# A change to a kernel

A Trainium2 kernel in Tile. Each change is traced through the code before it is run; then its result is given, and at the end why.

## The inputs

From the reference program:

~~~python
D_MODEL = 1024
BATCH = 1
SEQ = 1024
DEPTH = 2
N_HEADS = 8
N_KV_HEADS = 2
HEAD_DIM = 64
ATTN_WIDTH = N_HEADS * HEAD_DIM
KV_WIDTH = N_KV_HEADS * HEAD_DIM
WINDOW = 128
ROT_DIM = HEAD_DIM // 4
ROPE_THETA = 500000.0
HGRN_HEADS = 4
HGRN_HEAD_DIM = 128
HGRN_WIDTH = HGRN_HEADS * HGRN_HEAD_DIM
CHUNK = 64
NORM_EPS = 1e-6
MASK_VALUE = -1e30
SPLITS = (ATTN_WIDTH, KV_WIDTH, KV_WIDTH, ATTN_WIDTH,
          HGRN_WIDTH, HGRN_WIDTH, HGRN_WIDTH, HGRN_WIDTH,
          D_MODEL, D_MODEL)
IN_WIDTH = 2 * ATTN_WIDTH + 2 * KV_WIDTH + 4 * HGRN_WIDTH + 2 * D_MODEL
kernel_name = 'hybrid_swa_sink_hgrn2_gated_merge'
_drawn_inputs = setup_inputs
def setup_inputs(seed: int = 0) -> dict:
    key = jax.random.key(seed)
    ks = jax.random.split(key, 12)
    f32 = jnp.float32
    x = jax.random.normal(ks[0], (BATCH, SEQ, D_MODEL), f32)
    offsets = jax.random.randint(ks[1], (BATCH, 1), 0, 1024, dtype=jnp.int32)
    positions = (jnp.arange(SEQ, dtype=jnp.int32)[None, :] + offsets).astype(jnp.int32)
    norm_w = 1.0 + 0.02 * jax.random.normal(ks[2], (DEPTH, D_MODEL), f32)
    w_in = jax.random.normal(ks[3], (DEPTH, D_MODEL, IN_WIDTH), f32) * D_MODEL ** -0.5
    attn_sinks = 0.5 * jax.random.normal(ks[4], (DEPTH, N_HEADS), f32)
    hgrn_norm_w = 1.0 + 0.02 * jax.random.normal(ks[5], (DEPTH, HGRN_HEAD_DIM), f32)
    w_up_attn = jax.random.normal(ks[6], (DEPTH, ATTN_WIDTH, D_MODEL), f32) * ATTN_WIDTH ** -0.5
    w_up_hgrn = jax.random.normal(ks[7], (DEPTH, HGRN_WIDTH, D_MODEL), f32) * HGRN_WIDTH ** -0.5
    w_out = jax.random.normal(ks[8], (DEPTH, D_MODEL, D_MODEL), f32) * D_MODEL ** -0.5
    lb_logits = 0.1 * jax.random.normal(ks[9], (DEPTH, HGRN_WIDTH), f32)
    final_norm_w = 1.0 + 0.02 * jax.random.normal(ks[10], (D_MODEL,), f32)
    return {'x': x, 'positions': positions, 'norm_w': norm_w, 'w_in': w_in,
            'attn_sinks': attn_sinks, 'hgrn_norm_w': hgrn_norm_w, 'w_up_attn': w_up_attn,
            'w_up_hgrn': w_up_hgrn, 'w_out': w_out, 'lb_logits': lb_logits,
            'final_norm_w': final_norm_w}
def setup_inputs(seed=0):
    import zlib
    import numpy as np
    out = dict(_drawn_inputs(seed))
    spreads = {}
    factors = {'norm_w': 4.126,
     'attn_sinks': 27.08,
     'hgrn_norm_w': 6.191,
     'lb_logits': 8.0,
     'final_norm_w': 8.545}
    for name, (base, spread) in spreads.items():
        noise = np.random.default_rng([zlib.crc32(name.encode()), seed]).standard_normal(out[name].shape)
        drawn = base * np.exp(spread * noise) if base else spread * noise
        out[name] = __import__('jax').numpy.asarray(drawn.astype(out[name].dtype))
    for name, factor in factors.items():
        out[name] = (out[name] * factor).astype(out[name].dtype)
    return out
~~~

## The kernel

This version passes the check below.

~~~python
import math
from contextlib import ExitStack
import numpy as np
import concourse.bass as bass
import concourse.tile as tile
from concourse import mybir
from concourse._compat import with_exitstack
F32 = mybir.dt.float32
F32R = mybir.dt.float32r
I32 = mybir.dt.int32
AF = mybir.ActivationFunctionType
ALU = mybir.AluOpType
AX = mybir.AxisListType
P = 128
T = 1024
D = 1024
DEPTH = 2
NB = T // P
KT = D // P
NH = 8
HD = 64
NHG = 4
EPS = 1e-6
THETA = 500000.0
HALF = 8
IN_W = 5376
OQ, OKV, OZ, OQH, OF, OI, OG, OGA, OGH = 0, 512, 768, 1280, 1792, 2304, 2816, 3328, 4352
NLOW = 5
NSLOT = 36
@with_exitstack
def trunk_kernel(ctx, tc, x, positions, norm_w, w_in, attn_sinks, hgrn_norm_w, w_up_attn,
                 w_up_hgrn, w_out, lb_logits, final_norm_w, c_ident, c_band, c_diag, c_lev,
                 c_freq, out):
    nc = tc.nc
    V, S, G, PE = nc.vector, nc.scalar, nc.gpsimd, nc.tensor
    cp = ctx.enter_context(tc.tile_pool(name="cp", bufs=1))
    wp = ctx.enter_context(tc.tile_pool(name="wp", bufs=2))
    sp = ctx.enter_context(tc.tile_pool(name="sp", bufs=NSLOT))
    ap_ = ctx.enter_context(tc.tile_pool(name="ap", bufs=2))
    st = ctx.enter_context(tc.tile_pool(name="st", bufs=4))
    dp = ctx.enter_context(tc.tile_pool(name="dp", bufs=1, space=bass.MemoryType.DRAM))
    pj = ctx.enter_context(tc.tile_pool(name="pj", bufs=3, space=bass.MemoryType.PSUM))
    ps = ctx.enter_context(tc.tile_pool(name="ps", bufs=5, space=bass.MemoryType.PSUM))
    def slot(shape, name, dt=F32):
        return sp.tile(shape, dt, tag="slot", name=name)
    def bank(shape, name):
        return ps.tile(shape, F32, tag="bank", name=name)
    def bcast_row(row, nm, eng):
        t = slot([P, D], nm)
        eng.dma_start(t, row.rearrange("(o d) -> o d", o=1).broadcast_to([P, D]))
        return t
    xns = []
    wraws = {}
    for b in range(NB):
        xn = slot([P, D], f"x_{b}")
        nc.sync.dma_start(xn, x[0, b * P:(b + 1) * P])
        xns.append(xn)
        if b == 0:
            wb = bcast_row(norm_w[0], "nw_0", nc.sync)
            ident = cp.tile([P, P], F32, name="ident")
            nc.sync.dma_start(ident, c_ident)
        if b % 2:
            raw = wp.tile([P, KT, P], F32, tag="wraw", name=f"wr_z0_{b // 2}")
            c0 = OZ + (b // 2) * P
            nc.sync.dma_start(raw, w_in[0][:, c0:c0 + P].rearrange("(k p) c -> p k c", p=P))
            wraws[b // 2] = raw
    xd = dp.tile([T, D], F32, name="xd")
    def rsqrt(ssum, n, scale, nm):
        ms = st.tile([P, n], F32, tag=f"ms{n}", name=f"ms_{nm}")
        V.tensor_scalar(out=ms, in0=ssum, scalar1=scale, scalar2=EPS, op0=ALU.mult, op1=ALU.add)
        yi = st.tile([P, n], I32, tag=f"yi{n}", name=f"yi_{nm}")
        V.tensor_scalar(out=yi, in0=ms.bitcast(I32), scalar1=1, scalar2=None, op0=ALU.logical_shift_right)
        y = st.tile([P, n], F32, tag=f"y{n}", name=f"y_{nm}")
        V.tensor_scalar(out=y.bitcast(I32), in0=yi, scalar1=-1.0, scalar2=float(0x5F3759DF),
                        op0=ALU.mult, op1=ALU.add)
        t = st.tile([P, n], F32, tag=f"yt{n}", name=f"yt_{nm}")
        for _ in range(3):
            V.tensor_tensor(out=t, in0=y, in1=y, op=ALU.mult)
            V.scalar_tensor_tensor(out=t, in0=t, scalar=-0.5, in1=ms, op0=ALU.mult, op1=ALU.mult)
            V.scalar_tensor_tensor(out=y, in0=t, scalar=1.5, in1=y, op0=ALU.add, op1=ALU.mult)
        return y
    def split_w(raw, nm, k=KT):
        hi = wp.tile([P, k, P], F32R, tag="whi", name=f"whi_{nm}")
        lo = wp.tile([P, k, P], F32R, tag="wlo", name=f"wlo_{nm}")
        S.copy(hi, raw)
        V.tensor_tensor(out=lo, in0=raw, in1=hi.bitcast(F32), op=ALU.subtract)
        return hi, lo
    def chunk(w, c0, nm, k=KT):
        raw = wp.tile([P, k, P], F32, tag="wraw", name=f"wr_{nm}")
        nc.sync.dma_start(raw, w[:, c0:c0 + P].rearrange("(k p) c -> p k c", p=P))
        return split_w(raw, nm, k)
    def proj3(acc, terms):
        n = len(terms)
        for i, (lh, ll, rh, rl) in enumerate(terms):
            PE.matmul(acc, lhsT=ll, rhs=rh, start=i == 0, stop=False)
            PE.matmul(acc, lhsT=lh, rhs=rl, start=False, stop=False)
            PE.matmul(acc, lhsT=lh, rhs=rh, start=False, stop=i == n - 1)
    class HT:
        def __init__(self, nm):
            self.hi = [[slot([P, 2, 512], f"hh_{nm}_{a}_{j}", F32R) for j in range(KT // 2)] for a in range(2)]
            self.lo = [[slot([P, 2, 512], f"hl_{nm}_{a}_{j}", F32R) for j in range(KT // 2)] for a in range(2)]
        def half(self, a, k):
            return self.hi[a][k // 2][:, k % 2], self.lo[a][k // 2][:, k % 2]
        def block(self, b, k):
            a, o = b // 4, (b % 4) * P
            h, l = self.half(a, k)
            return h[:, o:o + P], l[:, o:o + P]
    def norm_scale(xn, wb, nm, dst, pool=True):
        ss = st.tile([P, 1], F32, tag="ss1", name=f"ss_{nm}")
        jk = ap_.tile([P, D], F32, tag="junk", name=f"jk_{nm}", bufs=1)
        S.activation(jk, xn, AF.Square, accum_out=ss)
        r = rsqrt(ss, 1, 1.0 / D, nm)
        if pool:
            G.tensor_tensor(out=dst, in0=xn, in1=wb, op=ALU.mult)
            V.tensor_scalar(out=dst, in0=dst, scalar1=r, scalar2=None, op0=ALU.mult)
        else:
            V.scalar_tensor_tensor(out=dst, in0=xn, scalar=r, in1=wb, op0=ALU.mult, op1=ALU.mult)
    def norm_block(xn, wb, hT, b, nm, pool=True):
        xs = slot([P, D], f"xs_{nm}")
        norm_scale(xn, wb, nm, xs, pool)
        a, o = b // 4, (b % 4) * P
        for g in range(2):
            tp = bank([P, 4, P], f"tp_{nm}_{g}")
            for j in range(4):
                k = 4 * g + j
                PE.transpose(tp[:, j], xs[:, k * P:(k + 1) * P], ident)
            for j in range(2):
                kp = 2 * g + j
                hi = hT.hi[a][kp][:, :, o:o + P]
                S.copy(hi, tp[:, 2 * j:2 * j + 2])
                V.tensor_tensor(out=hT.lo[a][kp][:, :, o:o + P], in0=tp[:, 2 * j:2 * j + 2],
                                in1=hi.bitcast(F32), op=ALU.subtract)
    def projA(w, c0, hT, nm, use, raw=None, first=False):
        wh, wl = chunk(w, c0, nm) if raw is None else split_w(raw, nm)
        for a, o, n in ([(0, 0, 256), (0, 256, 256), (1, 0, 512)] if first else [(0, 0, 512), (1, 0, 512)]):
            acc = pj.tile([P, n], F32, tag="pj", name=f"pj_{nm}_{a}_{o}")
            terms = []
            for k in range(KT):
                h, l = hT.half(a, k)
                terms.append((wh[:, k], wl[:, k], h[:, o:o + n], l[:, o:o + n]))
            proj3(acc, terms)
            use(a, slice(o, o + n), slice(a * 512 + o, a * 512 + o + n), acc)
    def split_rows(w, c0, n, nm):
        g = 1024 // n
        res = {}
        for k in range(0, KT, g):
            raw = wp.tile([P, g, n], F32, tag="wraw", name=f"wr_{nm}_{k}")
            nc.sync.dma_start(raw, w[k * P:(k + g) * P, c0:c0 + n].rearrange("(k p) c -> p k c", p=P))
            hi = slot([P, g, n], f"wh_{nm}_{k}", F32R)
            lo = slot([P, g, n], f"wl_{nm}_{k}", F32R)
            S.copy(hi, raw)
            V.tensor_tensor(out=lo, in0=raw, in1=hi.bitcast(F32), op=ALU.subtract)
            for j in range(g):
                res[k + j] = (hi[:, j], lo[:, j])
        return res
    hT = HT("0")
    for b in range(NB):
        norm_block(xns[b], wb, hT, b, f"n0_{b}", b % 2 == 1)
    band = cp.tile([P, 2 * P], F32, name="band")
    nc.sync.dma_start(band, c_band)
    mdiag = cp.tile([P, 32], F32, name="mdiag")
    nc.sync.dma_start(mdiag, c_diag)
    mlev = cp.tile([P, NLOW, 32], I32, name="mlev")
    nc.sync.dma_start(mlev, c_lev)
    freq = cp.tile([P, HALF], F32, name="freq")
    nc.sync.dma_start(freq, c_freq)
    posi = cp.tile([P, NB], I32, name="posi")
    nc.sync.dma_start(posi, positions.rearrange("o (b p) -> p (o b)", p=P))
    sink = cp.tile([P, DEPTH, NH], F32, name="sink")
    nc.sync.dma_start(sink, attn_sinks.rearrange("(o l) h -> o l h", o=1).broadcast_to([P, DEPTH, NH]))
    hnw = cp.tile([P, DEPTH], F32, name="hnw")
    nc.sync.dma_start(hnw, hgrn_norm_w.rearrange("l p -> p l"))
    lbl = cp.tile([P, DEPTH, NHG], F32, name="lbl")
    nc.sync.dma_start(lbl, lb_logits.rearrange("l (h p) -> p l h", p=P))
    lbm = cp.tile([P, NHG], F32, name="lbm")
    V.tensor_tensor(out=lbm, in0=lbl[:, 0], in1=lbl[:, 1], op=ALU.max)
    lbe = cp.tile([P, DEPTH, NHG], F32, name="lbe")
    for l in range(DEPTH):
        V.tensor_tensor(out=lbe[:, l], in0=lbl[:, l], in1=lbm, op=ALU.subtract)
    S.activation(lbe, lbe, AF.Exp)
    lbs = cp.tile([P, NHG], F32, name="lbs")
    V.tensor_tensor(out=lbs, in0=lbe[:, 0], in1=lbe[:, 1], op=ALU.add)
    V.reciprocal(lbs, lbs)
    lsm = cp.tile([P, DEPTH, NHG], F32, name="lsm")
    for l in range(DEPTH):
        V.tensor_tensor(out=lsm[:, l], in0=lbe[:, l], in1=lbs, op=ALU.mult)
    lb = cp.tile([P, DEPTH, NHG], F32, name="lb")
    V.tensor_tensor(out=lb[:, 0], in0=lsm[:, 0], in1=lsm[:, 0], op=ALU.subtract)
    lbc = cp.tile([P, NHG], F32, name="lbc")
    V.tensor_tensor(out=lbc, in0=lsm[:, 0], in1=lsm[:, 1], op=ALU.add)
    V.tensor_tensor(out=lb[:, 1], in0=lbc, in1=lsm[:, 0], op=ALU.subtract)
    oml = cp.tile([P, DEPTH, NHG], F32, name="oml")
    V.tensor_scalar(out=oml, in0=lb, scalar1=-1.0, scalar2=1.0, op0=ALU.mult, op1=ALU.add)
    posf = cp.tile([P, NB], F32, name="posf")
    V.tensor_copy(posf, posi)
    ang = cp.tile([P, NB, HALF], F32, name="ang")
    for b in range(NB):
        V.tensor_scalar(out=ang[:, b], in0=freq, scalar1=posf[:, b:b + 1], scalar2=None, op0=ALU.mult)
    nrn = cp.tile([P, NB, HALF], F32, name="nrn")
    big = 1.5 * 2.0 ** 23
    V.tensor_scalar(out=nrn, in0=ang, scalar1=1.0 / (2.0 * math.pi), scalar2=None, op0=ALU.mult)
    V.tensor_scalar(out=nrn, in0=nrn, scalar1=big, scalar2=None, op0=ALU.add)
    V.tensor_scalar(out=nrn, in0=nrn, scalar1=-big, scalar2=None, op0=ALU.add)
    rest = 2.0 * math.pi
    for bits in (2, 8, 8, 24):
        if bits == 24:
            c = float(np.float32(rest))
        else:
            e = math.floor(math.log2(rest))
            q = 2.0 ** (e - (7 if bits == 8 else 7))
            c = math.floor(rest / q) * q
        V.scalar_tensor_tensor(out=ang, in0=nrn, scalar=-c, in1=ang, op0=ALU.mult, op1=ALU.add)
        rest -= c
    V.tensor_scalar(out=ang, in0=ang, scalar1=3.1415925, scalar2=-3.1415925, op0=ALU.min, op1=ALU.max)
    cosd = cp.tile([P, NB, 2, HALF], F32, name="cosd")
    sind = cp.tile([P, NB, 2, HALF], F32, name="sind")
    S.activation(sind[:, :, 1], ang, AF.Sin)
    S.activation(nrn, ang, AF.Sin, scale=0.5)
    V.tensor_scalar(out=sind[:, :, 0], in0=sind[:, :, 1], scalar1=-1.0, scalar2=None, op0=ALU.mult)
    V.tensor_tensor(out=nrn, in0=nrn, in1=nrn, op=ALU.mult)
    for j in range(2):
        V.tensor_scalar(out=cosd[:, :, j], in0=nrn, scalar1=-2.0, scalar2=1.0, op0=ALU.mult, op1=ALU.add)
    scTs = []
    for j in range(2):
        t = cp.tile([P, NB, P], F32, name=f"scT{j}")
        G.memset(t, 0.0)
        scTs.append(t)
    for L in range(DEPTH):
        wi = w_in[L]
        zs = [[slot([P, 2, 512], f"z_{L}_{a}_{j}") for j in range(2)] for a in range(2)]
        for j in range(4):
            def use_z(a, o, t, acc, j=j):
                S.activation(zs[a][j // 2][:, j % 2, o], acc, AF.Silu)
            projA(wi, OZ + j * P, hT, f"z{L}_{j}", use_z, raw=wraws[j] if L == 0 else None, first=L == 0)
        wq = split_rows(wi, OQ, 512, f"q{L}")
        wkv = split_rows(wi, OKV, 256, f"kv{L}")
        prev = None
        for b in range(NB):
            nm = f"{L}_{b}"
            accq = pj.tile([P, 512], F32, tag="pj", name=f"pq_{nm}")
            acck = pj.tile([P, 256], F32, tag="pj", name=f"pk_{nm}")
            hb = [hT.block(b, k) for k in range(KT)]
            proj3(accq, [hb[k] + wq[k] for k in range(KT)])
            proj3(acck, [hb[k] + wkv[k] for k in range(KT)])
            qk = ap_.tile([P, 12, HD], F32, tag="qk", name=f"qk_{nm}")
            S.activation(qk[:, 0:8], accq.rearrange("p (h d) -> p h d", h=8), AF.Copy, scale=HD ** -0.5)
            for r in range(2):
                V.tensor_copy(qk[:, 8:12].rearrange("p (g r) d -> p g r d", g=2)[:, :, r],
                              acck[:, 0:128].rearrange("p (g d) -> p g d", g=2))
            vv = ap_.tile([P, 2, HD], F32, tag="vv", name=f"vv_{nm}", bufs=3)
            V.tensor_copy(vv, acck[:, 128:256].rearrange("p (g d) -> p g d", g=2))
            t1 = ap_.tile([P, 12, 16], F32, tag="t1", name=f"t1_{nm}")
            t2 = ap_.tile([P, 12, 16], F32, tag="t2", name=f"t2_{nm}")
            cb = cosd[:, b].rearrange("p j f -> p (j f)").unsqueeze(1).broadcast_to([P, 12, 16])
            G.tensor_tensor(out=t1, in0=qk[:, :, 0:16], in1=cb, op=ALU.mult)
            for j in range(2):
                sb = sind[:, b, j].unsqueeze(1).broadcast_to([P, 12, HALF])
                G.tensor_tensor(out=t2[:, :, j * 8:j * 8 + 8], in0=qk[:, :, 8 - j * 8:16 - j * 8], in1=sb,
                                op=ALU.mult)
            G.tensor_tensor(out=qk[:, :, 0:16], in0=t1, in1=t2, op=ALU.add)
            qT = ap_.tile([P, 4, P], F32, tag="qT", name=f"qT_{nm}")
            kT = ap_.tile([P, 2, P], F32, tag="kT", name=f"kT_{nm}", bufs=3)
            tp = bank([P, 4, P], f"tq_{nm}")
            for j in range(4):
                PE.transpose(tp[:, j], qk[:, 2 * j:2 * j + 2].rearrange("p h d -> p (h d)"), ident)
            S.copy(qT, tp)
            tp = bank([P, 2, P], f"tk_{nm}")
            for j in range(2):
                PE.transpose(tp[:, j], qk[:, 8 + 2 * j:10 + 2 * j].rearrange("p h d -> p (h d)"), ident)
            V.tensor_copy(kT, tp)
            parts = [0, 1] if b else [1]
            k0 = 0 if b else P
            mx = st.tile([P, NH], F32, tag="mx", name=f"mx_{nm}")
            ng = st.tile([P, NH], F32, tag="ng", name=f"ng_{nm}")
            sm = st.tile([P, NH], F32, tag="sm", name=f"sm_{nm}")
            es = st.tile([P, NH], F32, tag="es", name=f"es_{nm}")
            pts = []
            prs = [slot([P, 4, 2 * P], f"pr_{nm}_{g}") for g in range(2)]
            for g in range(2):
                scs = [bank([P, 2, 2 * P], f"sc_{nm}_{g}_{r}") for r in range(2)]
                for i in range(2):
                    for pt in parts:
                        for r in range(2):
                            rows = slice(r * HD, (r + 1) * HD)
                            PE.matmul(scs[r][:, i, pt * P:(pt + 1) * P], lhsT=qT[rows, 2 * g + i],
                                      rhs=(kT if pt else prev[0])[rows, g], start=True, stop=True)
                for i in range(2):
                    for r in range(2):
                        h = 4 * g + 2 * i + r
                        V.tensor_tensor_reduce(out=prs[g][:, h % 4, k0:], in0=scs[r][:, i, k0:], in1=band[:, k0:],
                                               scale=1.0, scalar=sink[:, L, h:h + 1], op0=ALU.add, op1=ALU.max,
                                               accum_out=mx[:, h:h + 1])
            V.tensor_scalar(out=ng, in0=mx, scalar1=-1.0, scalar2=None, op0=ALU.mult)
            V.tensor_tensor(out=es, in0=sink[:, L], in1=ng, op=ALU.add)
            S.activation(es, es, AF.Exp)
            for h in range(NH):
                pr = prs[h // 4][:, h % 4, k0:]
                S.activation(pr, pr, AF.Exp, bias=ng[:, h:h + 1], accum_out=sm[:, h:h + 1])
            V.tensor_tensor(out=sm, in0=sm, in1=es, op=ALU.add)
            V.reciprocal(sm, sm)
            for h in range(NH):
                pr = prs[h // 4][:, h % 4, k0:]
                V.tensor_scalar(out=pr, in0=pr, scalar1=sm[:, h:h + 1], scalar2=None, op0=ALU.mult)
            av = bank([P, 4, P], f"av_{nm}")
            for g in range(2):
                pT = slot([P, 2, 2, 2, P], f"pT_{nm}_{g}")
                for pt in parts:
                    tp = bank([P, 2, 2, P], f"tp_{nm}_{g}_{pt}")
                    for j in range(4):
                        PE.transpose(tp[:, j % 2, j // 2], prs[g][:, j, pt * P:(pt + 1) * P], ident)
                    if pt:
                        S.copy(pT[:, pt], tp)
                    else:
                        V.tensor_copy(pT[:, pt], tp)
                pts.append(pT)
            for g in range(2):
                for i, pt in enumerate(parts):
                    for r in range(2):
                        PE.matmul(av[r * HD:(r + 1) * HD, 2 * g:2 * g + 2].rearrange("p h q -> p (h q)"),
                                  lhsT=(vv if pt else prev[1])[:, g],
                                  rhs=pts[g][:, pt, r].rearrange("p h q -> p (h q)"),
                                  start=i == 0, stop=i == len(parts) - 1)
            o = (b % 4) * P
            for j in range(2):
                z = zs[b // 4][j][:, :, o:o + P]
                V.tensor_tensor(out=z, in0=av[:, 2 * j:2 * j + 2], in1=z, op=ALU.mult)
            prev = (kT, vv)
        bt = [[None] * 2 for _ in range(2)]
        for h in range(NHG):
            nm = f"{L}_{h}"
            f1 = slot([P, T], f"f1_{nm}")
            R = slot([P, T], f"R_{nm}")
            Q = slot([P, T], f"Q_{nm}")
            gs = slot([P, T], f"gs_{nm}")
            def use_f(a, o, t, acc):
                S.activation(f1[:, t], acc, AF.Sigmoid)
                S.activation(R[:, t], acc, AF.Sigmoid, scale=-1.0)
            def use_q(a, o, t, acc):
                S.activation(Q[:, t], acc, AF.Silu)
            def use_g(a, o, t, acc):
                S.activation(gs[:, t], acc, AF.Silu)
            projA(wi, OF + h * P, hT, f"f{nm}", use_f)
            projA(wi, OQH + h * P, hT, f"qh{nm}", use_q)
            if h == 0:
                wis = split_rows(wi, OI, 512, f"i{L}")
                it = [slot([P, NB, P], f"i_{L}_{j}") for j in range(NHG)]
                for b in range(NB):
                    acc = pj.tile([P, 512], F32, tag="pj", name=f"pi_{L}_{b}")
                    proj3(acc, [hT.block(b, k) + wis[k] for k in range(KT)])
                    for j in range(NHG):
                        if j % 2:
                            S.copy(it[j][:, b], acc[:, j * P:(j + 1) * P])
                        else:
                            V.tensor_copy(it[j][:, b], acc[:, j * P:(j + 1) * P])
            V.tensor_scalar(out=f1, in0=f1, scalar1=oml[:, L, h:h + 1], scalar2=lb[:, L, h:h + 1],
                            op0=ALU.mult, op1=ALU.add)
            V.tensor_scalar(out=R, in0=R, scalar1=oml[:, L, h:h + 1], scalar2=None, op0=ALU.mult)
            def low(lv):
                for c in range(NB):
                    for q in range(4):
                        o = c * P + q * 32
                        PE.matmul(lv[q * 32:(q + 1) * 32, c], lhsT=R[:, o:o + 32], rhs=Q[:, o:o + 32],
                                  start=True, stop=True)
            tab = slot([P, T], f"tab_{nm}")
            F = f1
            off = 0
            def grow(hh):
                nonlocal F, off
                n = T // (2 * hh)
                Fv = F[:, 0:2 * n].rearrange("p (n j) -> p n j", j=2)
                Qv = Q.rearrange("p (n j e) -> p n j e", j=2, e=hh)
                Rv = R.rearrange("p (n j e) -> p n j e", j=2, e=hh)
                V.tensor_tensor(out=Qv[:, :, 1], in0=Qv[:, :, 1], in1=Fv[:, :, 0:1].broadcast_to([P, n, hh]),
                                op=ALU.mult)
                V.tensor_tensor(out=Rv[:, :, 0], in0=Rv[:, :, 0], in1=Fv[:, :, 1:2].broadcast_to([P, n, hh]),
                                op=ALU.mult)
                Fn = tab[:, off:off + n]
                V.tensor_tensor(out=Fn, in0=Fv[:, :, 0], in1=Fv[:, :, 1], op=ALU.mult)
                off += n
                F = Fn
            acc = ap_.tile([P, NB, 32], F32, tag="acc", name=f"acc_{nm}")
            lvs = bank([P, 2, NB, 32], f"lv_{nm}_0")
            low(lvs[:, 0])
            V.tensor_tensor(out=Q, in0=Q, in1=f1, op=ALU.mult)
            V.tensor_tensor(out=acc, in0=lvs[:, 0], in1=mdiag.unsqueeze(1).broadcast_to([P, NB, 32]), op=ALU.mult)
            for lv in range(NLOW):
                j = (lv + 1) % 2
                if j == 0:
                    lvs = bank([P, 2, NB, 32], f"lv_{nm}_{lv + 1}")
                low(lvs[:, j])
                V.copy_predicated(acc, mlev[:, lv].unsqueeze(1).broadcast_to([P, NB, 32]), lvs[:, j])
                grow(1 << lv)
            scT = scTs[h % 2]
            for q in range(4):
                G.tensor_copy(scT[q * 32:(q + 1) * 32, :, q * 32:(q + 1) * 32], acc[q * 32:(q + 1) * 32])
            l32 = bank([P, NB, 32], f"l32_{nm}")
            for c in range(NB):
                for q in (0, 2):
                    o = c * P + q * 32
                    PE.matmul(l32[q * 32:(q + 1) * 32, c], lhsT=R[:, o:o + 32], rhs=Q[:, o + 32:o + 64],
                              start=True, stop=True)
            for q in (0, 2):
                S.copy(scT[q * 32:(q + 1) * 32, :, (q + 1) * 32:(q + 2) * 32], l32[q * 32:(q + 1) * 32])
            grow(32)
            l64 = bank([P, NB, 64], f"l64_{nm}")
            for c in range(NB):
                o = c * P
                PE.matmul(l64[0:64, c], lhsT=R[:, o:o + 64], rhs=Q[:, o + 64:o + 128], start=True, stop=True)
            S.copy(scT[0:64, :, 64:128], l64[0:64])
            grow(64)
            kn = slot([P, NB, P], f"kn_{nm}")
            for g in range(2):
                tp = bank([P, 4, P], f"tn_{nm}_{g}")
                for j in range(4):
                    PE.transpose(tp[:, j], R[:, (4 * g + j) * P:(4 * g + j + 1) * P], ident)
                S.copy(kn[:, 4 * g:4 * g + 4], tp)
            SS = slot([P, NB, P], f"S_{nm}")
            for g in range(2):
                kv = bank([P, 4, P], f"kv_{nm}_{g}")
                n = 4 if g == 0 else 3
                for j in range(n):
                    c = 4 * g + j
                    PE.matmul(kv[:, j], lhsT=kn[:, c], rhs=it[h][:, c], start=True, stop=True)
                for j in range(n):
                    c = 4 * g + j
                    if c == 0:
                        V.tensor_copy(SS[:, 1], kv[:, 0])
                    else:
                        V.scalar_tensor_tensor(out=SS[:, c + 1], in0=SS[:, c], scalar=F[:, c:c + 1],
                                               in1=kv[:, j], op0=ALU.mult, op1=ALU.add)
            ot = slot([P, NB, P], f"o_{nm}")
            so = st.tile([P, NB], F32, tag="so", name=f"so_{nm}")
            pos_ = []
            for g in range(2):
                po = bank([P, 4, P], f"po_{nm}_{g}")
                for j in range(4):
                    c = 4 * g + j
                    PE.matmul(po[:, j], lhsT=scT[:, c], rhs=it[h][:, c], start=True, stop=c == 0)
                    if c:
                        PE.matmul(po[:, j], lhsT=Q[:, c * P:(c + 1) * P], rhs=SS[:, c], start=False, stop=True)
                S.copy(ot[:, 4 * g:4 * g + 4], po)
                sq = ap_.tile([P, 4, P], F32, tag="junk", name=f"sq_{nm}_{g}", bufs=1)
                S.activation(sq, ot[:, 4 * g:4 * g + 4], AF.Square)
                V.tensor_reduce(out=so[:, 4 * g:4 * g + 4], in_=sq, axis=AX.X, op=ALU.add)
            ro = rsqrt(so, NB, 1.0 / P, f"o{nm}")
            V.tensor_tensor(out=ot, in0=ot, in1=ro.unsqueeze(2).broadcast_to([P, NB, P]), op=ALU.mult)
            projA(wi, OG + h * P, hT, f"g{nm}", use_g)
            for a in range(2):
                if h % 2 == 0:
                    bt[a][h // 2] = slot([P, 2, 512], f"b_{L}_{a}_{h // 2}")
                tp = bank([P, 4, P], f"tb_{nm}_{a}")
                for j in range(4):
                    PE.transpose(tp[:, j], ot[:, 4 * a + j], ident)
                V.scalar_tensor_tensor(out=bt[a][h // 2][:, h % 2], in0=tp.rearrange("p j q -> p (j q)"),
                                       scalar=hnw[:, L:L + 1], in1=gs[:, a * 512:(a + 1) * 512],
                                       op0=ALU.mult, op1=ALU.mult)
        def split_act(src, nm):
            res = []
            for a in range(2):
                row = []
                for j in range(2):
                    hi = slot([P, 2, 512], f"{nm}h_{a}_{j}", F32R)
                    lo = slot([P, 2, 512], f"{nm}l_{a}_{j}", F32R)
                    S.copy(hi, src[a][j])
                    V.tensor_tensor(out=lo, in0=src[a][j], in1=hi.bitcast(F32), op=ALU.subtract)
                    row.append((hi, lo))
                res.append(row)
            return res
        def up(a, m, wh, wl, src, dst, nm):
            acc = pj.tile([P, 512], F32, tag="pj", name=f"pu_{nm}")
            proj3(acc, [(wh[:, k], wl[:, k], src[a][k // 2][0][:, k % 2], src[a][k // 2][1][:, k % 2])
                        for k in range(4)])
            S.copy(dst, acc)
        asp = split_act(zs, f"a{L}")
        u1 = []
        for m in range(KT):
            u = slot([P, T], f"u1_{L}_{m}")
            wh, wl = chunk(w_up_attn[L], m * P, f"ua{L}_{m}", 4)
            for a in range(2):
                up(a, m, wh, wl, asp, u[:, a * 512:(a + 1) * 512], f"ua{L}_{m}_{a}")
            u1.append(u)
        bsp = split_act(bt, f"b{L}")
        u2 = [[slot([P, 2, 512], f"u2_{L}_{a}_{j}") for j in range(4)] for a in range(2)]
        for a in range(2):
            for m in range(KT):
                wh, wl = chunk(w_up_hgrn[L], m * P, f"uh{L}_{a}_{m}", 4)
                up(a, m, wh, wl, bsp, u2[a][m // 2][:, m % 2], f"uh{L}_{m}_{a}")
        mg = [[None] * KT for _ in range(2)]
        for m in range(KT):
            def use_a(a, o, t, acc, m=m):
                g = slot([P, 512], f"sa_{L}_{m}_{a}")
                S.activation(g, acc, AF.Sigmoid)
                uu = u1[m][:, a * 512:(a + 1) * 512]
                G.tensor_tensor(out=uu, in0=uu, in1=g, op=ALU.mult)
            def use_h(a, o, t, acc, m=m):
                g = slot([P, 512], f"sh_{L}_{m}_{a}")
                S.activation(g, acc, AF.Sigmoid)
                V.tensor_tensor(out=g, in0=g, in1=u2[a][m // 2][:, m % 2], op=ALU.mult)
                V.tensor_tensor(out=g, in0=g, in1=u1[m][:, a * 512:(a + 1) * 512], op=ALU.add)
                t = slot([P, 2, 512], f"mg_{L}_{m}_{a}", F32R)
                S.copy(t[:, 0], g)
                V.tensor_tensor(out=t[:, 1], in0=g, in1=t[:, 0].bitcast(F32), op=ALU.subtract)
                mg[a][m] = t
            projA(wi, OGA + m * P, hT, f"ga{L}_{m}", use_a)
            projA(wi, OGH + m * P, hT, f"gh{L}_{m}", use_h)
        last = L == DEPTH - 1
        def load_wo(n, nm):
            return split_rows(w_out[L], n * 512, 512, f"o{L}_{n}_{nm}")
        def out_part(b, n, wo, xn):
            acc = pj.tile([P, 512], F32, tag="pj", name=f"po_{L}_{b}_{n}")
            a, o = b // 4, (b % 4) * P
            proj3(acc, [(mg[a][k][:, 0, o:o + P], mg[a][k][:, 1, o:o + P]) + wo[k]
                        for k in range(KT)])
            V.tensor_tensor(out=xn[:, n * 512:(n + 1) * 512], in0=acc, in1=xn[:, n * 512:(n + 1) * 512], op=ALU.add)
        def load_x(b):
            xn = slot([P, D], f"xr_{L}_{b}")
            nc.sync.dma_start(xn, (x[0] if L == 0 else xd)[b * P:(b + 1) * P])
            return xn
        if last:
            wb = bcast_row(final_norm_w, "fnw", nc.sync)
            wo = [load_wo(n, "l") for n in range(2)]
            for b in range(NB):
                xn = load_x(b)
                for n in range(2):
                    out_part(b, n, wo[n], xn)
                y = slot([P, D], f"y_{b}")
                norm_scale(xn, wb, f"fin_{b}", y)
                nc.sync.dma_start(out[0, b * P:(b + 1) * P], y)
        else:
            wb = bcast_row(norm_w[L + 1], f"nw_{L + 1}", nc.sync)
            hTn = None
            order = [(0, 0), (0, 1), (1, 1), (1, 0)]
            wo = {}
            for a in range(2):
                xns = None
                for i in range(2):
                    aa, n = order[2 * a + i]
                    if (a, n) != (1, 1):
                        wo[n] = load_wo(n, f"{a}")
                    if xns is None:
                        xns = [load_x(4 * a + j) for j in range(4)]
                    for j in range(4):
                        b = 4 * a + j
                        out_part(b, n, wo[n], xns[j])
                        if i == 1:
                            nc.sync.dma_start(xd[b * P:(b + 1) * P], xns[j])
                            if hTn is None:
                                hTn = HT(f"{L + 1}")
                            norm_block(xns[j], wb, hTn, b, f"n{L + 1}_{b}")
            hT = hTn
def _constants():
    p = np.arange(P)
    q, k = p[:, None], np.arange(2 * P)[None, :] - P
    band = np.where((q - k >= 0) & (q - k < P), 0.0, -1e30).astype(np.float32)
    s, t = (p % 32)[:, None], np.arange(32)[None, :]
    diag = (s == t).astype(np.float32)
    lev = np.stack([(s // (2 * h) == t // (2 * h)) & (s % (2 * h) < h) & (t % (2 * h) >= h)
                    for h in (1, 2, 4, 8, 16)], axis=1).astype(np.int32)
    freq = np.power(np.float32(THETA), -np.arange(HALF, dtype=np.float32) * np.float32(2.0 / 16)).astype(np.float32)
    return {"c_ident": np.eye(P, dtype=np.float32), "c_band": band, "c_diag": diag, "c_lev": lev,
            "c_freq": np.ascontiguousarray(np.broadcast_to(freq, (P, HALF)))}
_INS = ["x", "positions", "norm_w", "w_in", "attn_sinks", "hgrn_norm_w", "w_up_attn", "w_up_hgrn",
        "w_out", "lb_logits", "final_norm_w"]
_OUTS = [((1, T, D), "float32")]
def kernel(**inputs):
    import concourse.bacc as _bacc
    from concourse.bass_utils import run_bass_kernel_spmd as _run
    nc = _bacc.Bacc("TRN2", target_bir_lowering=False, num_devices=1)
    given = {n: inputs[n] for n in _INS}
    given.update(_constants())
    arrays, args = {}, []
    for name, a in given.items():
        a = np.ascontiguousarray(a)
        arrays[f"in_{name}_dram"] = a
        args.append(nc.dram_tensor(f"in_{name}_dram", a.shape, mybir.dt.from_np(a.dtype), kind="ExternalInput").ap())
    for i, (shape, dtype) in enumerate(_OUTS):
        dt = mybir.dt.from_np(np.dtype(dtype))
        args.append(nc.dram_tensor(f"out_{i}_dram", shape, dt, kind="ExternalOutput").ap())
    with tile.TileContext(nc) as tc:
        trunk_kernel(tc, *args)
    r = _run(nc, [arrays], core_ids=[0])
    return r.results[0]["out_0_dram"]
~~~

## The check

Each version is built for the chip and then run in the instruction-level simulator with its race detector on. The run must end, and the outputs must be finite and agree with the reference within bounds. A version can fail by a data race, a semaphore race, a deadlock, NaN or inf, wrong values, a read of memory that it has not written, or a refusal by the build. The simulator fills memory that was never written with NaN and refuses most reads of bytes that still belong to an earlier tile. Tile gives a tile its slot at its first write; tiles of one tag take their slots in the order in which the code first writes them, while other ready work may be reordered; a deadlock over slots is found when the kernel is built.

## Change 1, to the kernel above

~~~diff
--- before.py
+++ after.py
@@ -45,9 +45,16 @@
         return sp.tile(shape, dt, tag="slot", name=name)
     def bank(shape, name):
         return ps.tile(shape, F32, tag="bank", name=name)
-    def bcast_row(row, nm, eng):
+    ones = cp.tile([1, P], F32, name="ones")
+    V.memset(ones, 1.0)
+    def bcast_row(row, nm):
+        r = slot([1, D], f"r_{nm}")
+        nc.sync.dma_start(r, row.rearrange("(o d) -> o d", o=1))
         t = slot([P, D], nm)
-        eng.dma_start(t, row.rearrange("(o d) -> o d", o=1).broadcast_to([P, D]))
+        for j in range(2):
+            b = bank([P, 512], f"b_{nm}_{j}")
+            PE.matmul(b, lhsT=ones, rhs=r[:, j * 512:(j + 1) * 512], start=True, stop=True)
+            S.copy(t[:, j * 512:(j + 1) * 512], b)
         return t
     xns = []
     wraws = {}
@@ -56,7 +63,7 @@
         nc.sync.dma_start(xn, x[0, b * P:(b + 1) * P])
         xns.append(xn)
         if b == 0:
-            wb = bcast_row(norm_w[0], "nw_0", nc.sync)
+            wb = bcast_row(norm_w[0], "nw_0")
             ident = cp.tile([P, P], F32, name="ident")
             nc.sync.dma_start(ident, c_ident)
         if b % 2:
@@ -517,8 +524,7 @@
             nc.sync.dma_start(xn, (x[0] if L == 0 else xd)[b * P:(b + 1) * P])
             return xn
         if last:
-            wb = bcast_row(final_norm_w, "fnw", nc.sync)
-            wo = [load_wo(n, "l") for n in range(2)]
+            wb = bcast_row(final_norm_w, "fnw")
             for b in range(NB):
                 xn = load_x(b)
                 for n in range(2):
@@ -527,7 +533,7 @@
                 norm_scale(xn, wb, f"fin_{b}", y)
                 nc.sync.dma_start(out[0, b * P:(b + 1) * P], y)
         else:
-            wb = bcast_row(norm_w[L + 1], f"nw_{L + 1}", nc.sync)
+            wb = bcast_row(norm_w[L + 1], f"nw_{L + 1}")
             hTn = None
             order = [(0, 0), (0, 1), (1, 1), (1, 0)]
             wo = {}
~~~

### Trace

1. The diff, hunk by hunk.
 - Helper hunk: adds `ones` ([1, 128] F32, pool `cp`) and a memset on the Vector engine. `bcast_row` now loads a [1, 1024] row `r` (tag "slot"), runs two matmuls into tag "bank" and two Scalar copies into `t` (tag "slot").
 - First call: `bcast_row(norm_w[0], "nw_0")`, the engine argument dropped.
 - Last-layer branch: the call to `bcast_row(final_norm_w, "fnw")` changes, and `wo = [load_wo(n, "l") for n in range(2)]` disappears (16 "slot" tiles).
 - Else branch: the call for `norm_w[L + 1]` changes.

2. Is the new matmul legal? `PE.matmul(b, lhsT=ones, rhs=r[:, j * 512:(j + 1) * 512], start=True, stop=True)` has K = 1, M = 128, N = 512. All operands are F32, both inputs start at partition 0, and the output is 512 × 4 = 2048 bytes, one bank. The Trainium skill's PSUM page caps a matmul output at one bank of 512 fp32 values, so it fits exactly. Each product is 1.0 × w, the sum has one term, and the result is the row on all 128 partitions. Legal.

3. Who writes the new operands first? `V.memset(ones, 1.0)` covers [1, 128] before any call. The DMA covers `r`, 1024 elements. j = 0 fills `t[:, 0:512]` and j = 1 fills `t[:, 512:1024]`. The name `b` inside the helper is local to it and does not disturb the loop's `b`. Tile tracks DMA to matmul to copy to the later readers of `wb`. The Scalar copies read PSUM and write SBUF, which is allowed. Closed.

4. Does `ones` still fit in SBUF? In bytes per partition: `sp` 36 × 4096 = 147456; `wp` 3 tags × 2 × 4096 = 24576; `cp` with `ones` 12920; `ap` 4096 + 6144 + 1536 + 1536 + 1536 + 4096 + 3072 + 2048 = 24064; `st` 80 + 512 + 512 + 128 = 1232. The total is 210248, against about 208 KiB. Padding the smallest tiles to 32 bytes adds under 1 KiB. PSUM stays at 3 + 5 = 8 banks. It fits.

5. Can the extra `r` slot block the start? Live at most before the first norms: x 8, `r` 1, `wb` 1, `xs` a few, HT 16. That is 26 plus the `xs` tiles; `r` needs only its DMA and two matmuls to be released, and each `xs` frees after its transposes. No cycle here.

6. What does `wo[n]` mean in the last branch now? `out_part(b, n, wo[n], xn)` remains, while the list that bound `wo` is gone. `wo` is a local of `trunk_kernel`, and with DEPTH = 2 the trip L = 0 takes the else branch first and binds `wo = {}` there. The name therefore exists at L = 1: no Python error. It holds keys 0 and 1 with the tiles of layer 0's `w_out[0]`.

7. Which tiles exactly? `order = [(0, 0), (0, 1), (1, 1), (1, 0)]`. At a = 0, i = 0: `wo[0]` loads as "0". At a = 0, i = 1: `wo[1]` loads as "0". At a = 1, i = 0: n = 1, the test `(a, n) != (1, 1)` is false, so the old `wo[1]` is reused. At a = 1, i = 1: n = 0, `wo[0]` is loaded anew as "1". Each load has n = 512, g = 2, four trips, one `hi` and one `lo` each: 8 slots. So 16 tiles from layer 0 are now read by the last layer's `out_part`, with values of the wrong layer if it ever runs.

8. What does that do to their lifetimes? Tile releases a tile only after all its accessors. Before the change, the last reader of `wo[1]` was a = 1, i = 0 of layer 0. Now its last reader is block b = 7 of layer 1. The same holds for the second `wo[0]`. Question: do 36 slots still suffice?

9. Count at a = 1, i = 1 of L = 0, when `wo[0]` "1" needs its 8 slots.
 - `mg[1]`: 8 tiles, still to be read by `out_part` with `wo[0]`.
 - `wo[1]`: 8, now held until layer 1.
 - `wb`: 1, needed by the norms of blocks 4 to 7.
 - `xns`: 4, loaded at i = 0 and updated again with n = 0.
 - `hTn` first half: 8, written by blocks 0 to 3 and read in layer 1.
 The sum is 29. Seven slots are free at most, and the eighth tile of `wo[0]` would be the 37th.

10. Could something among the 29 leave first? `mg[1]`, `xns` and `wb` all wait for n = 0 products, whose accumulation needs every k of `wo[0]`, so k = 6 and 7 including the eighth tile. `hTn` half 0 waits for projections of layer 1, where each `projA` also reads half 1, written only after those norms. `wo[1]` waits for layer 1's `out_part`, behind everything. Before the change, `wo[1]` freed its 8 after a = 1, i = 0, giving 29 of 36. Now nothing frees: a closed cycle.

11. Cross-check further on, ignoring step 9. In layer 1, 16 `wo` tiles + 16 HT tiles + 4 `zs` tiles = 36, with all of them still to be read. The first tile of `wq = split_rows(wi, OQ, 512, f"q{L}")` would be the 37th; HT is read until the gates, `zs` until `split_act`. The shortage does not depend on one borderline count.

12. Weighing. The broadcast by matmul is sound. The removed load leaves `wo` bound to layer 0's weights, which would mean wrong values, but the run does not reach them: the stretched lifetimes exhaust the 36 slots in program order of first writes, on every schedule. The forecast is a slot deadlock, found at build.

Verdict before the run: it deadlocks (chance of passing: 2 in 100).

### Result

The version deadlocked.

~~~text
DeadlockException: Deadlock detected!
Tile wl_o0_0_1_6_6837 (needed by I-6839, InstTensorTensor from kernel.py::159) is waiting for a slot of tag 'slot' of pool 'sp' (bufs=36); all of that tag's slots are held by hh_1_0_0_6447, hh_1_0_1_6448, hh_1_0_2_6449, hh_1_0_3_6450, hl_1_0_0_6455, hl_1_0_1_6456, hl_1_0_2_6457, hl_1_0_3_6458, mg_0_0_1_5324, mg_0_1_1_5456, mg_0_2_1_5588, mg_0_3_1_5720, mg_0_4_1_5852, mg_0_5_1_5984, mg_0_6_1_6116, mg_0_7_1_6248, nw_1_6253, wh_o0_0_1_0_6818, wh_o0_0_1_2_6824, wh_o0_0_1_4_6830, wh_o0_0_1_6_6836, wh_o0_1_0_0_6398, wh_o0_1_0_2_6404, wh_o0_1_0_4_6410, wh_o0_1_0_6_6416, wl_o0_0_1_0_6819, wl_o0_0_1_2_ [cut]
Tile wr_z1_3_7286 (needed by I-7287, InstDMACopy from kernel.py::97) is waiting for a slot of tag 'wraw' of pool 'wp' (bufs=2); all of that tag's slots are held by wr_o0_0_1_6_6834, wr_z1_2_7228.
Tile whi_z1_2_7230 (needed by I-7232, InstTensorCopy from kernel.py::92) is waiting for a slot of tag 'whi' of pool 'wp' (bufs=2); all of that tag's slots are held by whi_z1_0_7114, whi_z1_1_7172.
Tile po_0_7_0_7041 (needed by I-7042, InstMatmult from kernel.py::102) is waiting for a slot of tag 'pj' of pool 'pj' (bufs=3); all of that tag's slots are held by po_0_4_0_6840, po_0_5_0_6907, po_0_6_0_6974.
If the tiles on a line above must be live at the same time, raise bufs= for their tag or give some of them another tag.
  line 585, in kernel: with tile.TileContext(nc) as tc:
~~~

## Trying a fix

Steps 6 to 10 found it: `wo[n]` in the last branch still names layer 0's tiles. The message's waiting tile `wl_o0_0_1_6` is step 9's eighth, and the printed holders include four `wh_o0_1_0_*` tiles of the old `wo[1]`; the list is cut after `wl_o0_0_1_2_`. The last branch needs its own load.

~~~diff
--- before.py
+++ after.py
@@ -526,4 +526,5 @@
         if last:
             wb = bcast_row(final_norm_w, "fnw")
+            wo = [load_wo(n, "l") for n in range(2)]
             for b in range(NB):
                 xn = load_x(b)
~~~

With `wo` bound anew in the last branch, layer 0's tiles end at their last layer 0 reader, so step 9's 29 of 36 slots stand and the eight loads fit. The last branch holds 16 `mg`, 16 `wo` and `wb`: 33, leaving three for `xn` and `y`. The row tile `r` frees after its two matmuls, before `t` matters for long. Remaining risk: the fp32 broadcast matmul, or a tight slot order around `r`. Chance of passing: 88 in 100.

The patched version passed the check.

The run confirms that the restored load cures the fault, though the patched version was not run on a chip. The matmul broadcast stays; only the removal of the load is given up, and no other place needs mending. The forecast's "step 9's 29 of 36 slots stand" is wrong: that 29 includes the old `wo[1]`. With it released, 21 are held, and the eight new tiles make step 10's 29.

## Why change 1 failed

Two rules decide the case. In the code, `wo` is one local of `trunk_kernel`, so without its own assignment the last layer reads layer 0's binding. In Tile, a tile keeps its slot until all its accessors are done, so those reads hold the old tiles into layer 1. Before the change, `wo = [load_wo(n, "l") for n in range(2)]` rebound the name and ended layer 0's lifetimes within layer 0.

On a chip. The build stops while the instructions are being ordered, so no program exists and nothing reaches a chip.

The trace in hindsight. The trace's forecast was right, and step 9 decided it. Steps 6 to 8 and step 10 hold as well: the stale binding, the longer lifetimes and the closed cycle. The result settles the question in step 8 whether 36 slots still suffice. The later shortage in step 11 was never reached. The second fault of steps 6 and 7, layer 0's weights read in the last layer, was masked by the deadlock; the patched version does not have it, because it loads `wo` again under `if last:`.

To carry over. When a change deletes an assignment whose name is still read later, find the earlier binding that the read now reaches. Ask whether its values are the ones that the read needs, and recount the slots of that tag with the old tiles held until the new last reader.
